# A change to a kernel

A Trainium2 kernel in Tile for eight cores. Each change is traced through the code before it is run; then its result is given, and at the end why.

## The inputs

From the reference program:

~~~python
D_MODEL = 1024
BATCH = 1
SEQ = 256
DEPTH = 2
D_FF = 2816
CHUNK = 128
A_GROUPS = 4
A_GROUP_CH = 128
A_HALF = A_GROUPS * A_GROUP_CH
N_HEADS = 8
HEAD_DIM = 64
ATT_W = N_HEADS * HEAD_DIM
IDX_HEADS = 8
IDX_DIM = 64
TOPK_MAX = 256
Q_BLOCK = 128
ROPE_THETA = 10000.0
EPS = 1e-6
SPLIT_SIZES = (A_HALF, A_HALF, ATT_W, ATT_W, ATT_W, IDX_HEADS * IDX_DIM, IDX_DIM, IDX_HEADS, D_MODEL, D_MODEL)
SPLIT_POINTS = tuple(int(v) for v in np.cumsum(SPLIT_SIZES)[:-1])
N_IN = int(sum(SPLIT_SIZES))
kernel_name = "hybrid_gmlp_dsa_macaron"
_drawn_inputs = setup_float32
def setup_float32(seed: int = 0) -> dict:
    key = jax.random.key(0)
    ks = jax.random.split(key, 20)
    f32 = jnp.float32
    def nrm(k, shape, scale):
        return jax.random.normal(k, shape, f32) * scale
    def gain(k, shape):
        return 1.0 + 0.05 * jax.random.normal(k, shape, f32)
    return {
        "x": jax.random.normal(ks[0], (BATCH, SEQ, D_MODEL), f32),
        "ffn1_norm": gain(ks[1], (DEPTH, D_MODEL)),
        "ffn1_w_gu": nrm(ks[2], (DEPTH, D_MODEL, 2 * D_FF), D_MODEL ** -0.5),
        "ffn1_w_down": nrm(ks[3], (DEPTH, D_FF, D_MODEL), D_FF ** -0.5),
        "mix_norm": gain(ks[4], (DEPTH, D_MODEL)),
        "w_in": nrm(ks[5], (DEPTH, D_MODEL, N_IN), D_MODEL ** -0.5),
        "b_gate": nrm(ks[6], (DEPTH, 2 * D_MODEL), 0.02),
        "gmlp_ln_g": gain(ks[7], (DEPTH, A_HALF)),
        "gmlp_ln_b": nrm(ks[8], (DEPTH, A_HALF), 0.02),
        "gmlp_w_s": nrm(ks[9], (DEPTH, A_GROUPS, CHUNK, CHUNK), 0.5 * CHUNK ** -0.5),
        "gmlp_b_s": 1.0 + 0.1 * jax.random.normal(ks[10], (DEPTH, A_GROUPS, CHUNK), f32),
        "w_pa": nrm(ks[11], (DEPTH, A_HALF, D_MODEL), A_HALF ** -0.5),
        "w_pb": nrm(ks[12], (DEPTH, ATT_W, D_MODEL), ATT_W ** -0.5),
        "w_out": nrm(ks[13], (DEPTH, D_MODEL, D_MODEL), D_MODEL ** -0.5),
        "ffn2_norm": gain(ks[14], (DEPTH, D_MODEL)),
        "ffn2_w_gu": nrm(ks[15], (DEPTH, D_MODEL, 2 * D_FF), D_MODEL ** -0.5),
        "ffn2_w_down": nrm(ks[16], (DEPTH, D_FF, D_MODEL), D_FF ** -0.5),
        "final_norm": gain(ks[17], (D_MODEL,)),
    }
def setup_float32(seed=0):
    import zlib
    import numpy as np
    out = dict(_drawn_inputs(seed))
    spreads = {}
    factors = {'b_gate': 8.0, 'gmlp_ln_g': 5.261, 'gmlp_ln_b': 8.0}
    for name, (base, spread) in spreads.items():
        noise = np.random.default_rng([zlib.crc32(name.encode()), seed]).standard_normal(out[name].shape)
        drawn = base * np.exp(spread * noise) if base else spread * noise
        out[name] = __import__('jax').numpy.asarray(drawn.astype(out[name].dtype))
    for name, factor in factors.items():
        out[name] = (out[name] * factor).astype(out[name].dtype)
    return out
def setup_inputs():
    return {k: jnp.asarray(v).astype(jnp.bfloat16) for k, v in setup_float32(0).items()}
~~~

## The kernel

This version passes the check below.

~~~python
from contextlib import ExitStack
import numpy as np
import ml_dtypes
from concourse import bass, mybir
BF = mybir.dt.bfloat16
F32 = mybir.dt.float32
AF = mybir.ActivationFunctionType
OP = mybir.AluOpType
AX = mybir.AxisListType
ALL = [list(range(8))]
C8 = ("core_a", "core_b", "hbm")
C4 = ("core_a", "core_b")
D, T, L, FF = 1024, 256, 2, 2816
FS = FF // 8
NEG = -1.0e30
SENT = -3.0e38
EPS = 1e-6
ATT = 64 ** -0.5
MT = [(0, 128), (128, 128), (256, 96)]
GC = 0.7978845608028654
GK = 0.044715
def input_shard_spec():
    return {
        "mix_norm": (None, C8),
        "ffn2_norm": (None, C8),
        "final_norm": (C8,),
        "ffn1_w_down": (None, C8, None),
        "ffn2_w_down": (None, C8, None),
        "gmlp_ln_g": (None, C8),
        "gmlp_ln_b": (None, C8),
        "gmlp_w_s": (None, C4, None, None),
        "gmlp_b_s": (None, C4, None),
        "w_pa": (None, None, C8),
        "w_pb": (None, None, C8),
        "w_out": (None, None, C8),
    }
def _tables():
    bf = ml_dtypes.bfloat16
    p = np.arange(128)
    t = np.arange(T, dtype=np.float64)
    inv = 10000.0 ** (-(2.0 * (p % 32)) / 64.0)
    ang = inv[:, None] * t[None, :]
    cos = np.cos(ang)
    sin = np.sin(ang) * np.where((p % 64) < 32, -1.0, 1.0)[:, None]
    ident = np.eye(128)
    sel = np.zeros((128, 2, 8))
    for g in range(2):
        sel[p, g, g * 4 + p // 32] = 1.0
    cf = np.concatenate([cos, sin, ident, sel.reshape(128, 16)], axis=1).astype(np.float32)
    perm = np.zeros((128, 128))
    swap = (p // 64) * 64 + ((p % 64) + 32) % 64
    perm[swap, p] = 1.0
    delta = (p[:, None] % 32 == np.arange(32)[None, :]).astype(np.float64)
    tril = np.tril(np.ones((128, 128)))
    rep = np.zeros((128, 128))
    rep[p % 32, p] = 1.0
    ones = np.tile(np.array([[1.0 / D, 4.0 / D]]), (128, 1))
    cb = np.concatenate([ident, perm, delta, ones, tril, rep], axis=1).astype(bf)
    s = np.arange(T)
    cz = np.zeros((8, 32, T), np.float32)
    for r in range(8):
        tok = np.concatenate([c * 128 + r * 16 + np.arange(16) for c in range(2)])
        cz[r] = np.where(s[None, :] <= tok[:, None], 0.0, NEG)
    return cf, cb, cz
def kernel(tc, ins, outs):
    nc = tc.nc
    PE, DVE, ACT, POOL, SP = nc.tensor, nc.vector, nc.scalar, nc.gpsimd, nc.sync
    cf_np, cb_np, cz_np = _tables()
    cf_d = nc.inline_tensor(cf_np, name="cf_tab")
    cb_d = nc.inline_tensor(cb_np, name="cb_tab")
    cz_d = nc.inline_tensor(cz_np, name="cz_tab")
    out = outs[0]
    pid_sp = SP.partition_id()
    pid_v = DVE.partition_id()
    ET = mybir.EngineType
    with ExitStack() as es:
        P = es.enter_context(tc.sbuf_pool(name="persist", bufs=1))
        WP = es.enter_context(tc.sbuf_pool(name="wts", bufs=2))
        W2 = es.enter_context(tc.sbuf_pool(name="work", bufs=2))
        PS = es.enter_context(tc.psum_pool(name="ps", bufs=2))
        es.enter_context(tc.manual_schedule(engines={ET.PE, ET.DVE, ET.Activation, ET.Pool, ET.SP}))
        def dep(inst, on):
            tc.add_manual_dep(inst.ins, on.ins.name, mybir.DependencyInfo(
                mybir.DependencyClass.Sync, mybir.DependencyReason.DATA), reason="pace")
        queue = []
        def enq(cost, o, i, **kw):
            queue.append((cost, o, i, kw))
        def pump(budget, after=None):
            while queue and budget > 0:
                c, o, i, kw = queue.pop(0)
                q = SP.dma_start(o, i, **kw)
                if after is not None:
                    dep(q, after)
                budget -= c
        wgu, wd, mw = {}, {}, [{} for _ in range(L)]
        def plan_gu(f, l, parts=(0, 1), step=2):
            if (f, l) not in wgu:
                wgu[f, l] = WP.tile([128, 8, 2, FS], BF, name="wgu")
            t = wgu[f, l]
            src = ins[f"ffn{f}_w_gu"][l].rearrange("(k p) (g c) -> p k g c", p=128, g=2)
            for q in parts:
                for kh in range(0, 8, step):
                    enq(.275 * step, t[:, kh:kh + step, q, :], src[:, kh:kh + step, q, bass.ds(pid_sp * FS, FS)])
        def plan_d(f, l):
            t = WP.tile([128, 3, D], BF, name="wd")
            wd[f, l] = t
            src = ins[f"ffn{f}_w_down"][l]
            for j, (o, m) in enumerate(MT):
                enq(0.75, t[0:m, j, :], src[o:o + m, :])
        def w1(l, nm, shape, dt=BF):
            t = WP.tile(shape, dt, name=nm, bufs=1)
            mw[l][nm] = t
            return t
        def plan_qk1(l):
            wi = ins["w_in"][l].rearrange("(k p) n -> p k n", p=128)
            t = w1(l, "qk1", [128, 8, 128])
            enq(.75, t[:, :, 0:64], wi[:, :, bass.ds(pid_sp * 64 + 2560, 64)])
            enq(.75, t[:, :, 64:128], wi[:, :, 3072:3136])
        def plan_mix1(l):
            wi = ins["w_in"][l].rearrange("(k p) n -> p k n", p=128)
            t = w1(l, "wi", [128, 8, 8])
            enq(.45, t[:], wi[:, :, 3136:3144])
            t = w1(l, "vvu", [128, 8, 192])
            enq(.75, t[:, :, 0:64], wi[:, :, bass.ds(pid_sp * 64 + 512, 64)])
            enq(.75, t[:, :, 64:128], wi[:, :, bass.ds(pid_sp * 64, 64)])
            enq(.75, t[:, :, 128:192], wi[:, :, bass.ds(pid_sp * 64 + 2048, 64)])
            t = w1(l, "qk2", [128, 8, 128])
            enq(.75, t[:, :, 0:64], wi[:, :, bass.ds(pid_sp * 64 + 1024, 64)])
            enq(.75, t[:, :, 64:128], wi[:, :, bass.ds(pid_sp * 64 + 1536, 64)])
        def plan_g(l):
            wi = ins["w_in"][l].rearrange("(k p) n -> p k n", p=128)
            t = w1(l, "g", [128, 8, 2, 128])
            for j in range(2):
                for k in range(0, 8, 4):
                    enq(.75, t[:, k:k + 4, j, :], wi[:, k:k + 4, bass.ds(pid_sp * 128 + 3144 + j * 1024, 128)])
        def plan_small(l):
            t = w1(l, "ws", [128, 128])
            enq(.2, t[:], ins["gmlp_w_s"][l, 0])
            t = w1(l, "bs", [128, 1])
            enq(.06, t[:], ins["gmlp_b_s"][l].rearrange("o p -> p o"), allow_slow_non_contiguous=True)
            t = w1(l, "lng", [128, 2, 64])
            enq(.1, t[:, 0, :], ins["gmlp_ln_g"][l:l + 1, :].broadcast_to([128, 64]))
            enq(.1, t[:, 1, :], ins["gmlp_ln_b"][l:l + 1, :].broadcast_to([128, 64]))
            t = w1(l, "bg", [128, 2])
            for j in range(2):
                enq(.06, t[:, j:j + 1], ins["b_gate"][l:l + 1, bass.ds(pid_sp * 128 + j * 1024, 128)].rearrange("o p -> p o"), allow_slow_non_contiguous=True)
        def plan_mix3(l):
            pa = w1(l, "pa", [64, 8, 128])
            pb = w1(l, "pb", [64, 8, 128])
            wo = w1(l, "wo", [128, 8, 128])
            enq(.75, pa[:], ins["w_pa"][l].rearrange("(r p) n -> p r n", p=64))
            enq(.75, pb[:], ins["w_pb"][l].rearrange("(r p) n -> p r n", p=64))
            wos = ins["w_out"][l].rearrange("(r p) n -> p r n", p=128)
            for k in range(0, 8, 4):
                enq(.75, wo[:, k:k + 4], wos[:, k:k + 4])
        xin = P.tile([128, 2, D], BF, name="xin")
        cb = P.tile([128, cb_np.shape[1]], BF, name="cb")
        identb, permb = cb[:, 0:128], cb[:, 128:256]
        delta32, onesb, trilb, repb = cb[:, 256:288], cb[:, 288:290], cb[:, 290:418], cb[:, 418:546]
        g0 = P.tile([8, 128], BF, name="g0")
        SP.dma_start(xin[:, 0, :], ins["x"][0, 0:128, :])
        SP.dma_start(cb[:, 0:128], cb_d[:, 0:128])
        SP.dma_start(g0[:], ins["ffn1_norm"][0].rearrange("(k p) -> k p", p=128))
        SP.dma_start(xin[:, 1, :], ins["x"][0, 128:256, :])
        plan_gu(1, 0)
        pump(99)
        plan_d(1, 0)
        pump(99)
        SP.dma_start(cb[:, 128:546], cb_d[:, 128:546])
        xown = P.tile([128, 2, 128], BF, name="xown")
        SP.dma_start(xown[:], ins["x"][0].rearrange("(c p) f -> p c f", p=128)[:, :, bass.ds(pid_sp * 128, 128)])
        gains = P.tile([128, 7], BF, name="gains")
        for j, nm in ((2, "mix_norm"), (4, "ffn2_norm")):
            SP.dma_start(gains[:, j:j + 2], ins[nm].rearrange("l p -> p l"), allow_slow_non_contiguous=True)
        SP.dma_start(gains[:, 1:2], ins["ffn1_norm"][1:2, bass.ds(pid_sp * 128, 128)].rearrange("l p -> p l"), allow_slow_non_contiguous=True)
        SP.dma_start(gains[:, 6:7], ins["final_norm"].rearrange("(p o) -> p o", o=1), allow_slow_non_contiguous=True)
        cf = P.tile([128, cf_np.shape[1]], F32, name="cf")
        cosT, sinT, identf = cf[:, 0:256], cf[:, 256:512], cf[:, 512:640]
        sel = cf[:, 640:656].rearrange("p (g h) -> p g h", g=2)
        cz = P.tile([32, T], F32, name="cz")
        plan_qk1(0)
        enq(1.0, cf[:], cf_d[:, :])
        enq(.2, cz[:], cz_d[bass.ds(pid_sp, 1), :, :].rearrange("o p s -> (o p) s"))
        plan_small(0)
        pump(99)
        plan_mix1(0)
        warm_t = P.tile([128, 512], BF, name="warm")
        POOL.memset(warm_t[:], 0.0)
        mhalf = P.tile([128, 2], F32, name="mhalf")
        DVE.memset(mhalf[:], -0.5)
        hids = [P.tile([128, 384], BF, name=f"hid{h}") for h in range(2)]
        for t in hids:
            POOL.memset(t[:, FS:384], 0.0)
        gainf = P.tile([128, 7], F32, name="gainf")
        gainh = P.tile([128, 7], F32, name="gainh")
        xT = P.tile([128, 2, 128], F32, name="xT")
        xTg = P.tile([128, 2, 128], F32, name="xTg")
        xgt = [P.tile([128, 8, 128], BF, name=f"xg{i}") for i in range(4)]
        NX = 6 * L
        ssg = [P.tile([128, 8, 1], F32, name=f"ssg{i}") for i in range(NX)]
        rst = [P.tile([128, 8, 128], BF, name=f"rs{i}") for i in range(4)]
        qx = P.tile([128, 8, 2, 16], BF, name="qx")
        qxa = P.tile([128, 8, 2, 16], BF, name="qxa")
        kag = P.tile([128, 8, T], BF, name="kag")
        vag = P.tile([128, 8, 128], BF, name="vag")
        lst = P.tile([128, 8, 4], F32, name="lst")
        uag = P.tile([64, 8, T], BF, name="uag")
        oag = [P.tile([64, 8, 4, 32], BF, name=f"oag{g}") for g in range(2)]
        zag = [P.tile([128, 8, 128], BF, name=f"zag{h}") for h in range(2)]
        shared = xgt + ssg + rst + [qx, qxa, kag, vag, lst, uag] + oag + zag
        nex = 2 * NX + 4 * L + L * 10
        cc = es.enter_context(tc.collective(
            replica_groups=ALL, sems=nex, shared_outs=[t[:] for t in shared]))
        sems = list(cc.sems)
        def bcast(dst, src, dst_tile, repeat=None, rearrange=None, sizes=None):
            s = sems.pop(0)
            inc = cc.remote_dma_broadcast_einops(dst, src, remote_sem=s, repeat=repeat, rearrange=rearrange, sizes=sizes)
            cc.wait_inc(s, inc, acquire=[dst_tile[:]])
        act = ACT.activation
        cnt = [0]
        def warm(n, cols=512, after=None):
            ps = PS.tile([128, 512], F32, name="w", bufs=1)
            for _ in range(n):
                i = PE.matmul(ps[:, 0:cols], warm_t[:, 0:128], warm_t[:, 0:cols], start=True, stop=True)
                if after is not None:
                    dep(i, after)
        def publish(h, ps, half, gi, final=False):
            o = Src()
            o.n = cnt[0]
            cnt[0] += 1
            o.x = xgt[o.n % 4]
            gs = gainh if half else gainf
            coef = 0.5 if half else 1.0
            o.x4 = 0 if gi in (2, 3, 6) else 1
            xb = W2.tile([128, 128], BF, name="xb", bufs=3)
            o.xb = DVE.scalar_tensor_tensor(xb[:], ps[:], gs[:, gi:gi + 1], xTg[:, h, :], OP.mult, OP.add)
            if final:
                pt = PS.tile([128, 128], BF, name="c")
                PE.transpose(pt[:], xb[:], identb)
            else:
                bcast(o.x[:], xb[:], o.x, repeat="R p f -> S p R f")
            DVE.scalar_tensor_tensor(xT[:, h, :], ps[:], coef, xT[:, h, :], OP.mult, OP.add)
            o.sq = W2.tile([128, 128], BF, name="sq")
            act(o.sq[:], xT[:, h, :], AF.Square)
            if final:
                xb = W2.tile([128, 128], BF, name="xbT", bufs=2)
                DVE.tensor_copy(xb[:], pt[:])
                bcast(o.x[:], xb[:], o.x, repeat="R p f -> S p R f")
            return o
        def publish2(o):
            p1 = PS.tile([128, 1], F32, name="c")
            PE.matmul(p1[:], o.sq[:], onesb[:, o.x4:o.x4 + 1], start=True, stop=True)
            ss = W2.tile([128, 1], F32, name="ss", bufs=3)
            DVE.tensor_scalar(ss[:], p1[:], (4.0 if o.x4 else 1.0) * EPS / 8, None, OP.add)
            n = o.n
            bcast(ssg[n][:], ss[:], ssg[n], repeat="R p f -> S p R f")
            def ssq():
                v = W2.tile([128, 1], F32, name="v", bufs=3)
                DVE.tensor_reduce(v[:], ssg[n][:, :, 0], AX.X, OP.add)
                return v
            o.ssq = ssq
        def regain(gnext):
            act(xTg[:], xT[:], AF.Copy, scale=gainf[:, gnext:gnext + 1])
        class Src:
            pass
        def rstd(o):
            v = o.ssq()
            r = W2.tile([128, 1], F32, name="r", bufs=4)
            POOL.tensor_tensor(r[:], v[:], mhalf[:, 0:1], OP.pow)
            return r
        def rbc(r, dst):
            ps = PS.tile([128, 128], F32, name="c")
            PE.matmul(ps[:], r[:].broadcast_to([128, 128]), identf, start=True, stop=True)
            act(dst, ps[:], AF.Copy)
        def ffn(f, l, S, gi, ri, final=False, pump0=0, first=None, pre_mix=lambda: None):
            wg, w_d = wgu[f, l], wd[f, l]
            st8 = [Src(), Src()]
            def dgr(h):
                o = st8[h]
                o.dg = W2.tile([128, 128], BF, name="dgr")
                DVE.tensor_scalar(o.dg[:], identb, o.r[:], o.r[:], OP.mult, OP.mult)
            def gmm(h):
                o = st8[h]
                o.pg = PS.tile([128, FS], F32, name="a")
                for k in range(8):
                    i = PE.matmul(o.pg[:], S[h].x[:, k, :], wg[:, k, 0, :], start=k == 0, stop=k == 7)
                    if k == 0:
                        first = i
                return first
            def umm(h):
                o = st8[h]
                o.pu = PS.tile([128, FS], F32, name="b", bufs=1)
                for k in range(8):
                    i = PE.matmul(o.pu[:], S[h].x[:, k, :], wg[:, k, 1, :], start=k == 0, stop=k == 7)
                return i
            def gate(h):
                o = st8[h]
                th = W2.tile([128, FS], BF, name="th")
                act(th[:], o.pg[:], AF.Tanh, scale=o.r[:])
                o.a = W2.tile([128, FS], F32, name="a")
                DVE.scalar_tensor_tensor(o.a[:], th[:], 1.0, o.pg[:], OP.add, OP.mult)
            def hid(h):
                o = st8[h]
                DVE.tensor_tensor(hids[h][:, 0:FS], o.pu[:], o.a[:], OP.mult)
            def tr(h, eng):
                o = st8[h]
                pt = PS.tile([128, 3, 128], F32, name="c")
                for j in range(3):
                    PE.matmul(pt[:, j, :], hids[h][:, j * 128:j * 128 + 128], o.dg[:], start=True, stop=True)
                o.hT = W2.tile([128, 3, 128], BF, name="hT")
                if eng is ACT:
                    act(o.hT[:], pt[:], AF.Copy)
                else:
                    DVE.tensor_copy(o.hT[:], pt[:])
            def down(h, q):
                o = st8[h]
                if q == 0:
                    o.st = W2.tile([128, 8, 128], BF, name="st")
                for fts, tag in (((0, 1, 2, 3), "d"),) if q == 0 else (((4, 5), "d"), ((6, 7), "c")):
                    pd = PS.tile([128, len(fts), 128], F32, name=tag)
                    for fi, ft in enumerate(fts):
                        for j, (c0, m) in enumerate(MT):
                            i = PE.matmul(pd[:, fi, :], w_d[0:m, j, ft * 128:ft * 128 + 128], o.hT[0:m, j, :], start=j == 0, stop=j == 2)
                    if tag == "c" or q == 0:
                        act(o.st[:, fts[0]:fts[-1] + 1, :], pd[:], AF.Copy)
                    else:
                        DVE.tensor_copy(o.st[:, fts[0]:fts[-1] + 1, :], pd[:])
                if q == 1:
                    rr = rst[(ri * 2 + h) % 4]
                    bcast(rr[:], o.st[:], rr, rearrange="R p S f -> S p R f")
                return i
            def summ(h):
                rr = rst[(ri * 2 + h) % 4]
                ps = PS.tile([128, 128], F32, name="c")
                for k in range(8):
                    PE.matmul(ps[:], identb, rr[:, k, :], start=k == 0, stop=k == 7)
                return publish(h, ps, False, gi, final)
            st8[0].r = rstd(S[0])
            i = gmm(0)
            if not first:
                publish2(S[1])
            pump(pump0, i)
            if first:
                st8[1].r = rstd(S[1])
                gmm(1)
                gate(0)
                dgr(0)
                umm(0)
                hid(0)
                gate(1)
                dgr(1)
                umm(1)
                tr(0, ACT)
                first()
            else:
                umm(0)
                gate(0)
                dgr(0)
                st8[1].r = rstd(S[1])
                regain(gi)
                gmm(1)
                hid(0)
                tr(0, ACT)
                gate(1)
                umm(1)
                dgr(1)
            down(0, 0)
            hid(1)
            tr(1, DVE)
            i = down(0, 1)
            down(1, 0)
            down(1, 1)
            warm(2)
            o0 = summ(0)
            warm(2)
            o1 = summ(1)
            publish2(o0)
            pre_mix()
            return [o0, o1]
        def swap_w(l):
            m = mw[l]
            m["qk1s"] = WP.tile([128, 8, 128], BF, name="qk1s", bufs=1)
            sw = m["qk1s"][:].rearrange("p k (b h c) -> p (k b) h c", b=2, h=2)
            so = m["qk1"][:].rearrange("p k (b h c) -> p (k b) h c", b=2, h=2)
            for q in range(2):
                DVE.tensor_copy(sw[:, :, q, :], so[:, :, 1 - q, :])
        def setup(l):
            m = mw[l]
            wm = W2.tile([128, 128], BF, name="wm")
            DVE.tensor_tensor(wm[:], m["ws"][:], trilb, OP.mult)
            pw = PS.tile([128, 128], BF, name="c")
            PE.transpose(pw[:], wm[:], identb)
            m["wsT"] = WP.tile([128, 128], BF, name="wsT", bufs=1)
            act(m["wsT"][:], pw[:], AF.Copy)
            m["bgf"] = WP.tile([128, 2], F32, name="bgf", bufs=1)
            DVE.tensor_scalar(m["bgf"][:], m["bg"][:], 0.5, None, OP.mult)
            m["bsf"] = WP.tile([128, 1], F32, name="bsf", bufs=1)
            DVE.tensor_scalar(m["bsf"][:], m["bs"][:], 0.5, None, OP.mult)
            m["lnf"] = WP.tile([128, 2, 64], F32, name="lnf", bufs=1)
            DVE.tensor_scalar(m["lnf"][:], m["lng"][:], 0.5, None, OP.mult)
        def mixer(l, S, gi, pumps):
            m = mw[l]
            R1 = W2.tile([128, 2, 128], BF, name="R1", bufs=1)
            QK = W2.tile([128, 2, 128], BF, name="QK", bufs=1)
            rb = W2.tile([128, 2, 128], F32, name="rb", bufs=1)
            hown = W2.tile([128, 8, 4, 2, 16], BF, name="hown", bufs=1)
            vt = W2.tile([128, 2, 64], BF, name="vt", bufs=1)
            ls = W2.tile([128, 2, 2], F32, name="ls", bufs=1)
            yy = W2.tile([128, 2, 128], F32, name="yy", bufs=1)
            r, xs_, x2_, y_ = [None] * 2, [None] * 2, [None] * 2, [None] * 2
            first_mm = [None]
            def qkmm(w, h, tag="a"):
                pa = PS.tile([128, 128], F32, name=tag, bufs=1 if tag == "b" else 2)
                for k in range(8):
                    i = PE.matmul(pa[:], w[:, k, :], S[h].x[:, k, :], start=k == 0, stop=k == 7)
                    if k == 0:
                        first_mm[0] = i
                return pa
            def cs(tab, h):
                return tab[:, h * 128:h * 128 + 128]
            def index_q(h):
                pa = qkmm(m["qk1"], h)
                i0 = first_mm[0]
                pb = qkmm(m["qk1s"], h, "b")
                t1 = W2.tile([128, 128], F32, name="t1")
                t2 = W2.tile([128, 128], F32, name="t2")
                DVE.tensor_tensor(t1[:], pa[:], cs(cosT, h), OP.mult)
                DVE.tensor_tensor(t2[:], pb[:], cs(sinT, h), OP.mult)
                DVE.tensor_tensor(R1[0:64, h, :], t1[0:64], t2[0:64], OP.add)
                return (t1, t2), i0
            def vvu(h):
                pv = PS.tile([128, 192], F32, name="d")
                for k in range(8):
                    PE.matmul(pv[:], S[h].x[:, k, :], m["vvu"][:, k, :], start=k == 0, stop=k == 7)
                return pv
            def vvu_ev(h, pv):
                xs_[h] = W2.tile([128, 128], F32, name="gx")
                act(xs_[h][:], pv[:, 0:128], AF.Copy, scale=r[h][:])
                x2_[h] = W2.tile([128, 128], F32, name="gx2")
                act(x2_[h][:], pv[:, 0:128], AF.Square, scale=r[h][:])
                act(vt[:, h, :], pv[:, 128:192], AF.Copy, scale=r[h][:])
            def gelu1(h):
                x, x2 = xs_[h], x2_[h]
                DVE.scalar_tensor_tensor(x2[:], x2[:], 1.0 / GK, x[:], OP.add, OP.mult)
                y_[h] = W2.tile([128, 128], F32, name="gth")
                act(y_[h][:], x2[:], AF.Tanh, scale=GC * GK)
            def gelu2(h):
                th = y_[h]
                y_[h] = yy[:, h, :]
                DVE.scalar_tensor_tensor(yy[:, h, :], th[:], 1.0, xs_[h][:], OP.add, OP.mult)
                jk = W2.tile([128, 64], F32, name="jk2")
                act(jk[:], yy[:, h, 0:64], AF.Copy, scale=-1.0 / 512, accum_out=ls[:, h, 0:1])
                act(jk[:], yy[:, h, 0:64], AF.Square, scale=512 ** -0.5, accum_out=ls[:, h, 1:2])
            def own(h):
                DVE.tensor_copy(hown[:, :, :, h, :], S[h].x[:, :, bass.ds(pid_v * 16, 16)].unsqueeze(2).broadcast_to([128, 8, 4, 16]))
            def qk_evict(h, pa):
                xf = W2.tile([128, 128], F32, name="xf")
                act(xf[:], pa[:], AF.Copy)
                xs = W2.tile([128, 128], BF, name="xs")
                act(xs[:], pa[:], AF.Copy)
                return xf, xs
            def qk_perm(xs):
                pb = PS.tile([128, 128], F32, name="b", bufs=1)
                PE.matmul(pb[:], permb, xs[:], start=True, stop=True)
                pf = W2.tile([128, 128], F32, name="pf")
                act(pf[:], pb[:], AF.Copy)
                return pf
            def qk_fin(h, xf, pf):
                POOL.tensor_tensor(xf[:], xf[:], cs(cosT, h), OP.mult)
                POOL.tensor_tensor(pf[:], pf[:], cs(sinT, h), OP.mult)
                POOL.tensor_tensor(xf[:], xf[:], pf[:], OP.add)
                POOL.tensor_tensor(QK[:, h, :], xf[:], rb[:, h, :], OP.mult)
            r[0] = rstd(S[0])
            warm(2)
            ta, i = index_q(0)
            publish2(S[1])
            pump(pumps[0], i)
            own(0)
            DVE.tensor_tensor(ta[0][64:128], ta[0][64:128], ta[1][64:128], OP.add)
            r[1] = rstd(S[1])
            tb, _ = index_q(1)
            bcast(qx[64:128], R1[0:64].rearrange("p c (s q) -> p c s q", s=8), qx, rearrange="R p c S q -> S p R c q")
            rbc(r[0], rb[:, 0, :])
            rbc(r[1], rb[:, 1, :])
            own(1)
            DVE.tensor_tensor(tb[0][64:128], tb[0][64:128], tb[1][64:128], OP.add)
            for h, t_ in ((0, ta), (1, tb)):
                DVE.tensor_tensor(R1[64:128, h, :], t_[0][64:128], rb[64:128, h, :], OP.mult)
            paA = qkmm(m["qk2"], 0, "d")
            xsA = W2.tile([128, 128], BF, name="xs")
            act(xsA[:], paA[:], AF.Copy)
            t1A = W2.tile([128, 128], F32, name="t1a", bufs=1)
            t2A = W2.tile([128, 128], F32, name="t2a", bufs=1)
            DVE.tensor_tensor(t1A[:], paA[:], cs(cosT, 0), OP.mult)
            pvA = vvu(0)
            pbA = PS.tile([128, 128], F32, name="b", bufs=1)
            PE.matmul(pbA[:], permb, xsA[:], start=True, stop=True)
            pwi = PS.tile([128, 8], F32, name="c")
            for k in range(8):
                PE.matmul(pwi[:], hown[:, k].rearrange("p g c q -> p (g c q)"), m["wi"][:, k, :], start=k == 0, stop=k == 7)
            Wg = W2.tile([128, 2, 32], BF, name="Wg", bufs=1)
            wcol = W2.tile([128, 2], F32, name="wcol", bufs=1)
            for g in range(2):
                jk = W2.tile([128, 8], F32, name="jk")
                DVE.scalar_tensor_tensor(jk[:], pwi[:], 1.0, sel[:, g, :], OP.mult, OP.mult, accum_out=wcol[:, g:g + 1])
            DVE.tensor_scalar(Wg[:, 0, :], delta32, wcol[:, 0:1], None, OP.mult)
            vvu_ev(0, pvA)
            DVE.tensor_tensor(t2A[:], pbA[:], cs(sinT, 0), OP.mult)
            pvB = vvu(1)
            kif = R1[64:128].rearrange("p c t -> p (c t)")
            qf = qx[64:128].rearrange("p r c q -> p (r c q)")
            rl = W2.tile([128, 2, T], BF, name="rl", bufs=1)
            psc = []
            for g in range(2):
                p_ = PS.tile([128, T], F32, name="a")
                PE.matmul(p_[:], qf[:, g * 128:g * 128 + 128], kif, start=True, stop=True)
                psc.append(p_)
            act(rl[:, 0, :], psc[0][:], AF.Relu)
            act(Wg[:, 1, :], delta32, AF.Copy, scale=wcol[:, 1:2])
            DVE.tensor_scalar(rl[:, 1, :], psc[1][:], 0.0, None, OP.max)
            DVE.tensor_tensor(t1A[:], t1A[:], t2A[:], OP.add)
            vvu_ev(1, pvB)
            pss = PS.tile([32, T], F32, name="c")
            for g in range(2):
                PE.matmul(pss[:], Wg[:, g, :], rl[:, g, :], start=g == 0, stop=g == 1)
            work = W2.tile([32, T], F32, name="wk", bufs=1)
            DVE.tensor_tensor(work[:], pss[:], cz[:], OP.add)
            paB = qkmm(m["qk2"], 1, "d")
            DVE.tensor_tensor(QK[:, 0, :], t1A[:], rb[:, 0, :], OP.mult)
            xfB, xsB = qk_evict(1, paB)
            pfB = qk_perm(xsB)
            fill0 = [lambda: (gelu1(0), gelu1(1)), lambda: (gelu2(0), gelu2(1))]
            late = []
            def qk_send():
                qk_fin(1, xfB, pfB)
                for f_ in late:
                    f_()
            def stat_send():
                bcast(lst[:], ls[:].rearrange("p h c -> p (h c)"), lst, repeat="R p f -> S p R f")
            late.append(lambda: bcast(qxa[64:128], QK[0:64].rearrange("p c (s q) -> p c s q", s=8), qxa, rearrange="R p c S q -> S p R c q"))
            late.append(lambda: bcast(kag[64:128], QK[64:128].rearrange("p c t -> p (c t)"), kag, repeat="R p f -> S p R f"))
            late.append(lambda: bcast(vag[:], vt[:].rearrange("p c d -> p (c d)"), vag, repeat="R p f -> S p R f"))
            tg = []
            def gates(j):
                p_ = PS.tile([128, 2, 128], F32, name="a")
                for h in range(2):
                    for k in range(8):
                        PE.matmul(p_[:, h, :], m["g"][:, k, j, :], S[h].x[:, k, :], start=k == 0, stop=k == 7)
                gs = W2.tile([128, 2, 128], F32, name="gs")
                act(gs[:], p_[:], AF.Copy)
                th = W2.tile([128, 2, 128], F32, name=f"tg{j}", bufs=1)
                tg.append((gs, th))
            def gates_fin():
                for j in range(2):
                    gs, th = tg[j]
                    POOL.tensor_tensor(gs[:], gs[:], rb[:], OP.mult)
            st4 = W2.tile([128, 4], F32, name="st4")
            st42 = st4[:].rearrange("p (h c) -> p h c", h=2)
            m2 = W2.tile([128, 2], F32, name="m2")
            lr = W2.tile([128, 2], F32, name="lr")
            nb = W2.tile([128, 2], F32, name="nb")
            uT = W2.tile([64, 2, 128], BF, name="uT", bufs=1)
            vf = W2.tile([128, 2, 64], F32, name="vf", bufs=1)
            vn = W2.tile([128, 2, 64], BF, name="vn", bufs=1)
            def ln_rs():
                POOL.tensor_tensor(lr[:], m2[:], mhalf[:], OP.pow)
                POOL.tensor_tensor(nb[:], st42[:, :, 0], lr[:], OP.mult)
                for h in range(2):
                    act(vf[:, h, :], yy[:, h, 0:64], AF.Identity, scale=lr[:, h:h + 1], bias=nb[:, h:h + 1])
                POOL.tensor_tensor(vf[:], vf[:], m["lnf"][:, 0:1, :].broadcast_to([128, 2, 64]), OP.mult)
                POOL.tensor_tensor(vn[:], vf[:], m["lnf"][:, 1:2, :].broadcast_to([128, 2, 64]), OP.add)
            def mix():
                ubs = []
                for h in range(2):
                    pm = PS.tile([128, 64], F32, name="a")
                    PE.matmul(pm[:], m["wsT"][:], vn[:, h, :], start=True, stop=True)
                    ub = W2.tile([128, 64], BF, name="ub")
                    DVE.scalar_tensor_tensor(ub[:], pm[:], m["bsf"][:], yy[:, h, 64:128], OP.add, OP.mult)
                    ubs.append(ub)
                for h in range(2):
                    pu = PS.tile([64, 128], BF, name="c")
                    PE.transpose(pu[:], ubs[h][:], identb)
                    act(uT[:, h, :], pu[:], AF.Copy)
            def uag_send():
                bcast(uag[:], uT[:].rearrange("p h t -> p (h t)"), uag, repeat="R p f -> S p R f")
            def causal():
                for g in range(2):
                    PE.matmul(psA[g][:], repb[0:32], czb[:], start=False, stop=False, skip_group_check=True)
            psA = [None, None]
            def heads(g):
                psA[g] = PS.tile([128, T], F32, name="d")
                for j in range(4):
                    h8 = g * 4 + j
                    PE.matmul(psA[g][j * 32:j * 32 + 32, :], qxa[64:128, h8].rearrange("p c q -> p (c q)"), kag[64:128, h8, :],
                              start=True, stop=False, skip_group_check=True)
            fill = {
                0: [fill0[0], qk_send, lambda: gates(0)],
                2: [fill0[1], stat_send, lambda: gates(1)],
                4: [lambda: heads(0)],
                5: [lambda: heads(1), causal],
                8: [lambda: DVE.tensor_reduce(st4[:], lst[:].rearrange("p r c -> p c r"), AX.X, OP.add)],
                9: [lambda: DVE.scalar_tensor_tensor(m2[:], st42[:, :, 0], -1.0, st42[:, :, 0], OP.mult, OP.mult)],
                10: [lambda: DVE.tensor_tensor(m2[:], st42[:, :, 1], m2[:], OP.add)],
                11: [lambda: DVE.tensor_scalar(m2[:], m2[:], 0.0, 4 * EPS, OP.max, OP.add), ln_rs],
                12: [lambda: regain(gi)],
            }
            step = 0
            for it in range(8):
                m8 = W2.tile([32, 8], F32, name="m8")
                i = DVE.max(m8[:], work[:])
                pump(pumps[1], i)
                for f_ in fill.get(step, ()):
                    f_()
                step += 1
                i = DVE.match_replace(work[:], m8[:], work[:], SENT)
                if 4 <= it <= 6:
                    warm(2 if it < 6 else 1, after=i)
                for f_ in fill.get(step, ()):
                    f_()
                step += 1
            mkb = W2.tile([32, T], BF, name="mkb", bufs=1)
            i = DVE.tensor_scalar(mkb[:], work[:], -2.0e38, NEG, OP.is_gt, OP.mult)
            for g in range(2):
                PE.matmul(psA[g][:], repb[0:32], mkb[:], start=False, stop=True, skip_group_check=True)
            prs = []
            for g in range(2):
                mx = W2.tile([128, 1], F32, name="mx")
                DVE.tensor_reduce(mx[:], psA[g][:], AX.X, OP.max)
                nm = W2.tile([128, 1], F32, name="nm")
                DVE.tensor_scalar(nm[:], mx[:], -ATT, None, OP.mult)
                pr = W2.tile([128, T], BF, name="pr")
                sme = W2.tile([128, 1], F32, name="sme")
                act(pr[:], psA[g][:], AF.Exp, scale=ATT, bias=nm[:], accum_out=sme[:])
                prs.append((pr, sme))
            warm(2)
            mix()
            uag_send()
            gates_fin()
            dgs = []
            for g in range(2):
                rc = W2.tile([128, 1], F32, name="rc")
                DVE.reciprocal(rc[:], prs[g][1][:])
                dg = W2.tile([128, 128], BF, name="dg")
                i = DVE.tensor_scalar(dg[:], identb, rc[:], None, OP.mult)
                dgs.append(dg)
                if g == 0:
                    pump(pumps[2], i)
            pTs = []
            for g in range(2):
                pt = PS.tile([128, 2, 128], F32, name="a")
                for j in range(2):
                    PE.matmul(pt[:, j, :], prs[g][0][:, j * 128:j * 128 + 128], dgs[g][:], start=True, stop=True)
                pT = W2.tile([128, 2, 128], BF, name="pT")
                if g == 0:
                    act(pT[:], pt[:], AF.Copy)
                else:
                    DVE.tensor_copy(pT[:], pt[:])
                pTs.append(pT)
            for g in range(2):
                po = PS.tile([64, 4, 32], F32, name="d")
                for j in range(4):
                    for kb in range(2):
                        PE.matmul(po[:, j, :], vag[:, g * 4 + j, kb * 64:kb * 64 + 64], pTs[g][:, kb, j * 32:j * 32 + 32], start=kb == 0, stop=kb == 1)
                ob = W2.tile([64, 4, 32], BF, name="ob")
                if g == 0:
                    act(ob[:], po[:], AF.Copy)
                    for j in range(2):
                        act(tg[j][1][:], tg[j][0][:], AF.Tanh, scale=0.5, bias=m["bgf"][:, j:j + 1])
                else:
                    i = DVE.tensor_copy(ob[:], po[:])
                bcast(oag[g][:].rearrange("p r h q -> p r (h q)"), ob[:].rearrange("p h q -> p (h q)"), oag[g], repeat="R p f -> S p R f")
            pump(pumps[3], i)
            zas = []
            for h in range(2):
                py = PS.tile([128, 128], F32, name="c")
                for k in range(8):
                    PE.matmul(py[:], m["pa"][:, k, :], uag[:, k, h * 128:h * 128 + 128], start=k == 0, stop=k == 7)
                za = W2.tile([128, 128], F32, name="za")
                DVE.scalar_tensor_tensor(za[:], tg[0][1][:, h, :], 1.0, py[:], OP.add, OP.mult)
                zas.append(za)
            for h in range(2):
                py = PS.tile([128, 8, 16], F32, name="a")
                for k in range(8):
                    PE.matmul(py[:], m["pb"][:, k, :], oag[k // 4][:, :, k % 4, h * 16:h * 16 + 16], start=k == 0, stop=k == 7)
                zb = W2.tile([128, 128], F32, name="zb")
                DVE.scalar_tensor_tensor(zb[:], tg[1][1][:, h, :], 1.0, py[:].rearrange("p r q -> p (r q)"), OP.add, OP.mult)
                z = W2.tile([128, 128], BF, name="z")
                DVE.tensor_tensor(z[:], zb[:], zas[h][:], OP.add)
                bcast(zag[h][:], z[:], zag[h], repeat="R p f -> S p R f")
            warm(3)
            res = []
            for h in range(2):
                po = PS.tile([128, 128], F32, name="a")
                for k in range(8):
                    PE.matmul(po[:], m["wo"][:, k, :], zag[h][:, k, :], start=k == 0, stop=k == 7)
                res.append(publish(h, po, True, gi))
            publish2(res[0])
            warm(2)
            return res
        warm(4)
        pgm = PS.tile([128, 8], BF, name="c")
        PE.transpose(pgm[:], g0[:], identb[0:8, 0:8])
        g0f = P.tile([128, 8], F32, name="g0f")
        DVE.tensor_copy(g0f[:], pgm[:])
        S0 = []
        for h in range(2):
            o = Src()
            xt = xgt[2 + h]
            o.x = xt
            ss0 = P.tile([128, 1], F32, name=f"ss0_{h}")
            S0.append((o, xt, ss0))
        def load_x(h):
            o, xt, ss0 = S0[h]
            for q in range(2):
                pt = PS.tile([128, 4, 128], BF, name="d")
                for j in range(4):
                    k = q * 4 + j
                    PE.transpose(pt[:, j, :], xin[:, h, k * 128:k * 128 + 128], identb)
                DVE.tensor_tensor(xt[:, q * 4:q * 4 + 4, :], pt[:], g0f[:, q * 4:q * 4 + 4].unsqueeze(2).broadcast_to([128, 4, 128]), OP.mult)
            jk = W2.tile([128, D], BF, name="jkx", bufs=1)
            act(jk[:], xin[:, h, :], AF.Square, scale=2.0 * D ** -0.5, accum_out=ss0[:])
            DVE.tensor_scalar(ss0[:], ss0[:], 4 * EPS, None, OP.add)
            o.ssq = lambda: ss0
        load_x(0)
        czb = P.tile([32, T], BF, name="czb")
        started = []
        load_x(1)
        def own_x():
            DVE.tensor_copy(gainf[:, 1:7], gains[:, 1:7])
            DVE.tensor_scalar(gainh[:, 1:7], gainf[:, 1:7], 0.5, None, OP.mult)
            for h in range(2):
                pt = PS.tile([128, 128], BF, name="c")
                PE.transpose(pt[:], xown[:, h, :], identb)
                act(xT[:, h, :], pt[:], AF.Copy)
            regain(2)
            DVE.tensor_copy(czb[:], cz[:])
        S = [s[0] for s in S0]
        plan_g(0)
        for l in range(L):
            last = l == L - 1
            g2 = 6 if last else 1
            S = ffn(1, l, S, 2 + l, 2 * l, pump0=(4.2, 5.6)[l],
                    first=own_x if l == 0 else None, pre_mix=lambda: (swap_w(l), setup(l)))
            if l == 0:
                plan_mix3(l)
            plan_gu(2, l)
            plan_d(2, l)
            if l == 0:
                plan_gu(1, l + 1)
            S = mixer(l, S, 4 + l, (2.1, .75, .7, 1.0))
            if not last:
                plan_d(1, l + 1)
                plan_qk1(l + 1)
                plan_small(l + 1)
                plan_mix1(l + 1)
                plan_g(l + 1)
                plan_mix3(l + 1)
            S = ffn(2, l, S, g2, 2 * l + 1, final=last, pump0=6)
        publish2(S[1])
        for h in range(2):
            rr = rstd(S[h])
            ot = W2.tile([128, D], BF, name="ot", bufs=2)
            DVE.tensor_scalar(ot[:], S[h].x[:].rearrange("p r f -> p (r f)"), rr[:], None, OP.mult)
            SP.dma_start(out[0, h * 128:h * 128 + 128, :], ot[:])
~~~

## The check

Each version is built for the chip and then run in the instruction-level simulator with its race detector on. The run must end, and the outputs must be finite and agree with the reference within bounds. A version can fail by a data race, a semaphore race, a deadlock, NaN or inf, wrong values, a read of memory that it has not written, or a refusal by the build. The simulator fills memory that was never written with NaN and refuses most reads of bytes that still belong to an earlier tile. Tile gives a tile its slot at its first write; tiles of one tag take their slots in the order in which the code first writes them, while other ready work may be reordered; a deadlock over slots is found when the kernel is built.

## Change 1, to the kernel above

~~~diff
--- before.py
+++ after.py
@@ -83,11 +83,15 @@
             tc.add_manual_dep(inst.ins, on.ins.name, mybir.DependencyInfo(
                 mybir.DependencyClass.Sync, mybir.DependencyReason.DATA), reason="pace")
         queue = []
+        key = [None]
         def enq(cost, o, i, **kw):
-            queue.append((cost, o, i, kw))
+            queue.append((cost, o, i, kw, key[0]))
+        def need(*k):
+            while any(q[4] == k for q in queue):
+                pump(.01)
         def pump(budget, after=None):
             while queue and budget > 0:
-                c, o, i, kw = queue.pop(0)
+                c, o, i, kw, _ = queue.pop(0)
                 q = SP.dma_start(o, i, **kw)
                 if after is not None:
                     dep(q, after)
@@ -97,6 +101,7 @@
             if (f, l) not in wgu:
                 wgu[f, l] = WP.tile([128, 8, 2, FS], BF, name="wgu")
             t = wgu[f, l]
+            key[0] = ("gu", f, l)
             src = ins[f"ffn{f}_w_gu"][l].rearrange("(k p) (g c) -> p k g c", p=128, g=2)
             for q in parts:
                 for kh in range(0, 8, step):
@@ -104,12 +109,14 @@
         def plan_d(f, l):
             t = WP.tile([128, 3, D], BF, name="wd")
             wd[f, l] = t
+            key[0] = ("d", f, l)
             src = ins[f"ffn{f}_w_down"][l]
             for j, (o, m) in enumerate(MT):
                 enq(0.75, t[0:m, j, :], src[o:o + m, :])
         def w1(l, nm, shape, dt=BF):
             t = WP.tile(shape, dt, name=nm, bufs=1)
             mw[l][nm] = t
+            key[0] = (nm, l)
             return t
         def plan_qk1(l):
             wi = ins["w_in"][l].rearrange("(k p) n -> p k n", p=128)
@@ -146,10 +153,10 @@
                 enq(.06, t[:, j:j + 1], ins["b_gate"][l:l + 1, bass.ds(pid_sp * 128 + j * 1024, 128)].rearrange("o p -> p o"), allow_slow_non_contiguous=True)
         def plan_mix3(l):
             pa = w1(l, "pa", [64, 8, 128])
+            enq(.75, pa[:], ins["w_pa"][l].rearrange("(r p) n -> p r n", p=64))
             pb = w1(l, "pb", [64, 8, 128])
+            enq(.75, pb[:], ins["w_pb"][l].rearrange("(r p) n -> p r n", p=64))
             wo = w1(l, "wo", [128, 8, 128])
-            enq(.75, pa[:], ins["w_pa"][l].rearrange("(r p) n -> p r n", p=64))
-            enq(.75, pb[:], ins["w_pb"][l].rearrange("(r p) n -> p r n", p=64))
             wos = ins["w_out"][l].rearrange("(r p) n -> p r n", p=128)
             for k in range(0, 8, 4):
                 enq(.75, wo[:, k:k + 4], wos[:, k:k + 4])
@@ -272,8 +279,9 @@
             ps = PS.tile([128, 128], F32, name="c")
             PE.matmul(ps[:], r[:].broadcast_to([128, 128]), identf, start=True, stop=True)
             act(dst, ps[:], AF.Copy)
-        def ffn(f, l, S, gi, ri, final=False, pump0=0, first=None, pre_mix=lambda: None):
+        def ffn(f, l, S, gi, ri, final=False, pump0=0, first=None):
             wg, w_d = wgu[f, l], wd[f, l]
+            need("gu", f, l)
             st8 = [Src(), Src()]
             def dgr(h):
                 o = st8[h]
@@ -364,6 +372,7 @@
                 gate(1)
                 umm(1)
                 dgr(1)
+            need("d", f, l)
             down(0, 0)
             hid(1)
             tr(1, DVE)
@@ -375,7 +384,6 @@
             warm(2)
             o1 = summ(1)
             publish2(o0)
-            pre_mix()
             return [o0, o1]
         def swap_w(l):
             m = mw[l]
@@ -398,7 +406,7 @@
             DVE.tensor_scalar(m["bsf"][:], m["bs"][:], 0.5, None, OP.mult)
             m["lnf"] = WP.tile([128, 2, 64], F32, name="lnf", bufs=1)
             DVE.tensor_scalar(m["lnf"][:], m["lng"][:], 0.5, None, OP.mult)
-        def mixer(l, S, gi, pumps):
+        def mixer(l, S, gi, pumps, pre):
             m = mw[l]
             R1 = W2.tile([128, 2, 128], BF, name="R1", bufs=1)
             QK = W2.tile([128, 2, 128], BF, name="QK", bufs=1)
@@ -470,18 +478,21 @@
                 POOL.tensor_tensor(pf[:], pf[:], cs(sinT, h), OP.mult)
                 POOL.tensor_tensor(xf[:], xf[:], pf[:], OP.add)
                 POOL.tensor_tensor(QK[:, h, :], xf[:], rb[:, h, :], OP.mult)
+            publish2(S[1])
+            for nm in ("qk1", "wi", "vvu", "qk2", "ws", "bs", "lng", "bg"):
+                need(nm, l)
+            pre()
             r[0] = rstd(S[0])
             warm(2)
             ta, i = index_q(0)
-            publish2(S[1])
             pump(pumps[0], i)
-            own(0)
             DVE.tensor_tensor(ta[0][64:128], ta[0][64:128], ta[1][64:128], OP.add)
             r[1] = rstd(S[1])
             tb, _ = index_q(1)
             bcast(qx[64:128], R1[0:64].rearrange("p c (s q) -> p c s q", s=8), qx, rearrange="R p c S q -> S p R c q")
             rbc(r[0], rb[:, 0, :])
             rbc(r[1], rb[:, 1, :])
+            own(0)
             own(1)
             DVE.tensor_tensor(tb[0][64:128], tb[0][64:128], tb[1][64:128], OP.add)
             for h, t_ in ((0, ta), (1, tb)):
@@ -542,6 +553,7 @@
             late.append(lambda: bcast(vag[:], vt[:].rearrange("p c d -> p (c d)"), vag, repeat="R p f -> S p R f"))
             tg = []
             def gates(j):
+                need("g", l)
                 p_ = PS.tile([128, 2, 128], F32, name="a")
                 for h in range(2):
                     for k in range(8):
@@ -569,18 +581,6 @@
                     act(vf[:, h, :], yy[:, h, 0:64], AF.Identity, scale=lr[:, h:h + 1], bias=nb[:, h:h + 1])
                 POOL.tensor_tensor(vf[:], vf[:], m["lnf"][:, 0:1, :].broadcast_to([128, 2, 64]), OP.mult)
                 POOL.tensor_tensor(vn[:], vf[:], m["lnf"][:, 1:2, :].broadcast_to([128, 2, 64]), OP.add)
-            def mix():
-                ubs = []
-                for h in range(2):
-                    pm = PS.tile([128, 64], F32, name="a")
-                    PE.matmul(pm[:], m["wsT"][:], vn[:, h, :], start=True, stop=True)
-                    ub = W2.tile([128, 64], BF, name="ub")
-                    DVE.scalar_tensor_tensor(ub[:], pm[:], m["bsf"][:], yy[:, h, 64:128], OP.add, OP.mult)
-                    ubs.append(ub)
-                for h in range(2):
-                    pu = PS.tile([64, 128], BF, name="c")
-                    PE.transpose(pu[:], ubs[h][:], identb)
-                    act(uT[:, h, :], pu[:], AF.Copy)
             def uag_send():
                 bcast(uag[:], uT[:].rearrange("p h t -> p (h t)"), uag, repeat="R p f -> S p R f")
             def causal():
@@ -623,17 +623,28 @@
             for g in range(2):
                 PE.matmul(psA[g][:], repb[0:32], mkb[:], start=False, stop=True, skip_group_check=True)
             prs = []
+            ubs = []
+            for h in range(2):
+                pm = PS.tile([128, 64], F32, name="a")
+                PE.matmul(pm[:], m["wsT"][:], vn[:, h, :], start=True, stop=True)
+                ubs.append(pm)
+            warm(2)
             for g in range(2):
                 mx = W2.tile([128, 1], F32, name="mx")
                 DVE.tensor_reduce(mx[:], psA[g][:], AX.X, OP.max)
+                ub = W2.tile([128, 64], BF, name="ub")
+                DVE.scalar_tensor_tensor(ub[:], ubs[g][:], m["bsf"][:], yy[:, g, 64:128], OP.add, OP.mult)
                 nm = W2.tile([128, 1], F32, name="nm")
                 DVE.tensor_scalar(nm[:], mx[:], -ATT, None, OP.mult)
                 pr = W2.tile([128, T], BF, name="pr")
                 sme = W2.tile([128, 1], F32, name="sme")
                 act(pr[:], psA[g][:], AF.Exp, scale=ATT, bias=nm[:], accum_out=sme[:])
                 prs.append((pr, sme))
-            warm(2)
-            mix()
+                pu = PS.tile([64, 128], BF, name="c")
+                PE.transpose(pu[:], ub[:], identb)
+                ubs[g] = pu
+            for h in range(2):
+                act(uT[:, h, :], ubs[h][:], AF.Copy)
             uag_send()
             gates_fin()
             dgs = []
@@ -670,6 +681,8 @@
                     i = DVE.tensor_copy(ob[:], po[:])
                 bcast(oag[g][:].rearrange("p r h q -> p r (h q)"), ob[:].rearrange("p h q -> p (h q)"), oag[g], repeat="R p f -> S p R f")
             pump(pumps[3], i)
+            for nm in ("pa", "pb", "wo"):
+                need(nm, l)
             zas = []
             for h in range(2):
                 py = PS.tile([128, 128], F32, name="c")
@@ -739,15 +752,15 @@
         for l in range(L):
             last = l == L - 1
             g2 = 6 if last else 1
-            S = ffn(1, l, S, 2 + l, 2 * l, pump0=(4.2, 5.6)[l],
-                    first=own_x if l == 0 else None, pre_mix=lambda: (swap_w(l), setup(l)))
+            S = ffn(1, l, S, 2 + l, 2 * l, pump0=(4.2, 6.9)[l],
+                    first=own_x if l == 0 else None)
             if l == 0:
                 plan_mix3(l)
             plan_gu(2, l)
             plan_d(2, l)
             if l == 0:
                 plan_gu(1, l + 1)
-            S = mixer(l, S, 4 + l, (2.1, .75, .7, 1.0))
+            S = mixer(l, S, 4 + l, (1.4, .75, .7, 1.0), lambda: (swap_w(l), setup(l)))
             if not last:
                 plan_d(1, l + 1)
                 plan_qk1(l + 1)
~~~

### Trace

1. Hunks in order.
 - `enq` stores a fifth field, `key[0]`. `need(*k)` pumps until no entry has that key, and `pump` unpacks five fields.
 - `plan_gu`, `plan_d` and `w1` set the key.
 - `plan_mix3` places each `enq` right after its `w1`.
 - `ffn` loses `pre_mix` and gains `need("gu", f, l)` and `need("d", f, l)`.
 - `mixer` gains `pre`. `publish2(S[1])`, eight `need` calls and `pre()` open it, and `own(0)` moves below the two `rbc`.
 - `gates` gets `need("g", l)`.
 - `mix()` is dissolved into the softmax section (PSUM tags "a", "c", "w").
 - `need` for pa, pb and wo precedes the output projections.
 - The budgets 5.6 and 2.1 become 6.9 and 1.4.

2. Does every queue entry carry the right key? `plan_mix1` calls `w1(l, "wi", ...)` and then `enq`, and the same holds for "vvu" and "qk2". `plan_small` calls `w1` before each group. `plan_g` calls `w1` once for four entries. Had `plan_mix3` kept its old order, all its entries would be tagged ("wo", l); the moved lines prevent that. `cf` and `cz` take ("qk1", 0), but `pump(99)` drains them. `need("qk1", 0)` builds the tuple `("qk1", 0)`, equal to the stored one. Each `pump(.01)` pops one entry, so the loop ends.

3. Layer 0 by hand. Before `ffn(1, 0)` the queue holds mix1 (.45 + 5 × .75 = 4.2) and g (4 × .75). `pump(4.2)` takes exactly mix1. After it the queue is g 4 entries, pa, pb, wo 2, gu(2,0) 8 × .55, d(2,0) 3, gu(1,1) 8.
 - In the mixer the opening `need` calls find nothing.
 - `pump(1.4)` takes two g entries (1.4, .65, −.1).
 - At `it` = 0, `pump(.75)` takes the third. Then `gates(0)` at step 0 needs the fourth, and `need("g", l)` issues it before the matmuls are written. Without that call the smaller budget would have left one quarter of g unwritten; the call closes it.
 - `it` = 1 to 4 take pa, pb, wo, wo. `it` = 5 to 7 take two gu(2,0) entries each, and `pump(.7)` the last two. `pump(1.0)` takes two of d(2,0).
 - `ffn(2, 0)` with 6 takes the last d(2,0), eight gu(1,1), and two of d(1,1). `need("d", 2, 0)` is then empty.

4. Layer 1. The queue at `ffn(1, 1)` holds d(1,1) .75, qk1 1.5, small .58, mix1 4.2, g 3.0, mix3 3.0. With 6.9, after d, qk1 and small 4.07 is left; wi leaves 3.62, three vvu 1.37, and two qk2 −.13. So all of mix1 goes out, and the mixer's early `need` calls find nothing. The mixer then repeats step 3 with gu(2,1) and d(2,1). The final `pump0=6` sends the last d(2,1) entry before `need("d", 2, 1)`.

5. Can an earlier DMA on SP block on a slot whose release needs a later DMA? `wgu` has two slots: gu(1,1) follows gu(1,0), whose readers are in `ffn(1, 0)`; gu(2,1) follows gu(2,0), read in `ffn(2, 0)`. For `wd`, d(1,1) follows d(1,0), and d(2,1) follows d(2,0). The one-slot tiles of layer 1 (qk1, wi, vvu, qk2, small) are pumped inside `ffn(1, 1)`, and their layer 0 readers stand in `mixer(0)`. Every release belongs to work written before the DMA that takes the slot. The pacing dependence is on `i`, the first matmul of `gmm(0)`, which of the queued loads needs only gu(1,1), already issued. No cycle appears.

6. `pre()` inside the mixer: does anything read its tiles earlier? `m["qk1s"]`, `wsT`, `bgf`, `bsf` and `lnf` are first looked up in `index_q(0)`, `mix` code, `act(..., bias=m["bgf"]...)` and `ln_rs`, all after the `pre()` line. `m = mw[l]` is the same dictionary that `swap_w` fills. The lambda is called within its own iteration, so `l` is right. Its inputs are in earlier pumps by steps 3 and 4.

7. Does the moved `publish2(S[1])` change counts or starve a slot? It is called once per source as before: in the mixer for `ffn(1, l)` results, in `ffn` without `first` for mixer results, and at the end for the last. The pop order from `sems` is the same program on all cores. `ssg[n]` is a separate buffer per `n`, so no remote write falls on live data. On tag "c" the sequence is the `summ` tiles, p1 of o0, p1 of S[1], `pw`; each is evicted by a DVE or ACT instruction written before the tile two places later. `o.sq` for half 1 was written in `publish`, and its tag has two slots. `ss` has three.

8. `own(0)` now follows the `rbc` calls. It writes `hown` half 0 from `S[0].x`, and the only reader is `pwi`, further down. `S[0].x` is next overwritten by a broadcast four publishes later, after the whole selection that depends on `pwi`. Nothing between reads `hown`, so the move is harmless.

9. The dissolved `mix`. PSUM tag "a", two slots: gates(0), gates(1), then pm0, pm1, then `pt` of `pTs`. The gate tiles are freed by `act(gs[:], p_[:], AF.Copy)`, at steps 0 and 2. Both pm are live together, which two slots allow, and nothing else takes "a" until the DVE reads at `ub`. By hand, g = 0: `ubs[0]` is pm0, `ub` reads it, then `ubs[0] = pu`; g = 1: `ubs[1]` is still pm1, then replaced. The closing loop copies pu0 and pu1 into `uT`. Tag "c" holds just those two; the next "c" tile is `py` of pa, after both ACT copies.

10. Engine order there. PE: mask matmuls, pm0, pm1, warm, pu0, pu1. DVE: mx0, ub0, nm0, mx1, ub1, nm1. ACT: Exp0, Exp1, uT0, uT1. pm waits for `vn`, made by POOL in `ln_rs` at step 11 from DVE and ACT work already written. pu0 waits for ub0, which waits for pm0 and mx0; pm0 is earlier on PE, mx0 on DVE. No instruction waits for a later one on its own queue.

11. Operand legality: `scalar_tensor_tensor` takes `pm` from PSUM, `yy` from SBUF and a pointer scalar from SBUF, so one tensor input from PSUM, within the limit that the Trainium skill's page "PSUM — Partial Sum Buffer" gives for VectorE. The transposed [128, 64] bf16 tile goes to a bf16 [64, 128] PSUM tile with even unit-step runs. psA, pm, pu and w lie under different tags, and that page places a collision only within one bank and quadrant, so an Exp on psA beside a transpose is safe.

12. Weighing. No fault was found. The riskiest new access is the read of the fourth g quarter in `gates(0)` under the 1.4 budget, closed by `need("g", l)`. Next is the joint life of pm and pu, closed by the two slots of "a" and "c". The builder's placement of collective waits is not printed, but their order per engine stays consistent. The forecast is a pass.

Verdict before the run: it passes the check (chance of passing: 93 in 100).

### Result

The version passed the check.

## Why change 1 passed

A near version read memory that it had not written, or went out of bounds:

~~~text
concourse.bass_interp.WorkerFailure: Worker process crashed during simulation: 2 (exit code 1), 3 (exit code 1), 6 (exit code 1), 7 (exit code 1), 8 (exit code 1)
Worker 2 raised RuntimeError: Attempt to read data for sbuf tensor qk2_972 (id: 190) accessed memory that's potentially conflicting with
- qk2_159 (line 111, id: 22)
(The other workers' errors are in this exception's `raised`, and on stderr.)
~~~

From that version to this one (the hunks that bear on the fault; 6 others are left out):

~~~diff
--- before.py
+++ after.py
@@ -84,9 +84,13 @@
                 mybir.DependencyClass.Sync, mybir.DependencyReason.DATA), reason="pace")
         queue = []
+        key = [None]
         def enq(cost, o, i, **kw):
-            queue.append((cost, o, i, kw))
+            queue.append((cost, o, i, kw, key[0]))
+        def need(*k):
+            while any(q[4] == k for q in queue):
+                pump(.01)
         def pump(budget, after=None):
             while queue and budget > 0:
-                c, o, i, kw = queue.pop(0)
+                c, o, i, kw, _ = queue.pop(0)
                 q = SP.dma_start(o, i, **kw)
                 if after is not None:
@@ -111,4 +117,5 @@
             t = WP.tile(shape, dt, name=nm, bufs=1)
             mw[l][nm] = t
+            key[0] = (nm, l)
             return t
         def plan_qk1(l):
@@ -471,4 +480,6 @@
                 POOL.tensor_tensor(QK[:, h, :], xf[:], rb[:, h, :], OP.mult)
             publish2(S[1])
+            for nm in ("qk1", "wi", "vvu", "qk2", "ws", "bs", "lng", "bg"):
+                need(nm, l)
             pre()
             r[0] = rstd(S[0])
@@ -543,4 +554,5 @@
             tg = []
             def gates(j):
+                need("g", l)
                 p_ = PS.tile([128, 2, 128], F32, name="a")
                 for h in range(2):
@@ -739,5 +753,5 @@
             last = l == L - 1
             g2 = 6 if last else 1
-            S = ffn(1, l, S, 2 + l, 2 * l, pump0=(4.2, 6.2)[l],
+            S = ffn(1, l, S, 2 + l, 2 * l, pump0=(4.2, 6.9)[l],
                     first=own_x if l == 0 else None)
             if l == 0:
~~~

The tightest place is `qk2` in `mixer(1)`: `paA = qkmm(m["qk2"], 0, "d")` runs before the first `pump(pumps[1], i)`, so both halves must be issued by then.

In the near version, nothing in `gates` pulled entries early, so `ffn(1, 1)` began with one gu(1,1) entry and all three d(1,1) entries still queued. From 6.2, these leave 3.4, `qk1` 1.9, the small weights 1.32, `wi` .87, and two `vvu` entries −.63. `pump(1.4)` then takes the third `vvu` (.65) and one `qk2` half (−.1). The second half is not issued before the matmuls. Those bytes still belong to layer 0's tile, hence the read of `qk2_972` conflicting with `qk2_159`.

Here `need("g", l)` draws one entry forward in layer 0, so only one d(1,1) entry is left over. The 6.9 budget then issues both `qk2` halves, ending at −.13, and `need("qk2", l)` would issue them under any budget. By the same count 6.9 without any `need` would also issue both `qk2` halves in time, in `pump(1.4)`. But `pump(.75)` at `it` = 0 of layer 1 would then take only the first `g` entry, and `gates(0)` would read the second before it is issued; not run.

The deciding rule comes from the code and the message: a read gets no wait for a DMA that the code issues only after it, so the read meets the slot's former tile.

On a chip. No chip run of this version is shown, and a pass in the simulator leaves that open.

The trace in hindsight. The forecast was right. Step 4 decided it: its count from 6.9 down to −.13, with all of mix1 issued, is exact.

Step 3 is false in "Then `gates(0)` at step 0 needs the fourth": `gates(0)` reads `j` = 0, the first two entries. Also false there is "would have left one quarter of g unwritten": without `need`, `pump(.75)` at `it` = 1 issues the fourth before `gates(1)` at step 2.

Step 12 repeats it, calling "the fourth g quarter in `gates(0)`" the riskiest read; that read does not occur, and `qk2` in layer 1 is the tight one.

The result settles the doubt over the builder's collective waits for this simulator run. Step 7's list leaves out `ffn(1, 1)`, which calls `publish2(S[1])` for the second result of `ffn(2, 0)`; its one call per source holds. The other counts hold.

To carry over. When a pump budget shrinks in a queue shared across layers, carry the leftover entries into the next layer and check that each tile's last piece is issued before its first reader. A by-key drain placed before that reader makes the order independent of the budgets.
